# A change to a kernel

A Trainium2 kernel in Tile for eight cores. Each change is traced through the code before it is run; then its result is given, and at the end why.

## The reference

~~~python
import jax, jax.numpy as jnp
from jax import lax
import numpy as np
D_MODEL = 1024
BATCH = 1
SEQ = 512
DEPTH = 1
CHUNK = 64
LEFT_CHUNKS = 8
HEAD_DIM = 64
N_HEADS_A = 8
N_HEADS_B = 8
WIDTH_A = N_HEADS_A * HEAD_DIM
WIDTH_B = N_HEADS_B * HEAD_DIM
MAX_REL = 128
N_REL = 2 * MAX_REL + 1
QUERY_BLOCK = 128
D_FF = 2816
CONV_WIDTH = 3
IN_WIDTH = 3 * WIDTH_A + 3 * WIDTH_B + 2 * D_MODEL
EPS = 1e-6
kernel_name = "hybrid_chunked_stickbreaking_convglu_block"
def rms_norm(x, gain):
    xf = x.astype(jnp.float32)
    y = xf * lax.rsqrt(jnp.mean(xf * xf, axis=-1, keepdims=True) + EPS)
    return (y * gain.astype(jnp.float32)).astype(x.dtype)
def chunked_attention(q, k, v, q_gain, k_gain, rel_bias):
    b, s, h, dh = q.shape
    nc = s // CHUNK
    band = (LEFT_CHUNKS + 1) * CHUNK
    q = rms_norm(q, q_gain)
    k = rms_norm(k, k_gain)
    qc = q.reshape(b, nc, CHUNK, h, dh)
    pad = ((0, 0), (LEFT_CHUNKS * CHUNK, 0), (0, 0), (0, 0))
    kp = jnp.pad(k, pad).reshape(b, nc + LEFT_CHUNKS, CHUNK, h, dh)
    vp = jnp.pad(v, pad).reshape(b, nc + LEFT_CHUNKS, CHUNK, h, dh)
    kb = jnp.concatenate([kp[:, i:i + nc] for i in range(LEFT_CHUNKS + 1)], axis=2)
    vb = jnp.concatenate([vp[:, i:i + nc] for i in range(LEFT_CHUNKS + 1)], axis=2)
    scores = jnp.einsum('bnqhd,bnkhd->bnhqk', qc, kb).astype(jnp.float32) * (dh ** -0.5)
    r = jnp.arange(CHUNK)[:, None]
    key_off = jnp.arange(band)[None, :] - LEFT_CHUNKS * CHUNK
    rel = r - key_off
    idx = jnp.clip(rel, -MAX_REL, MAX_REL) + MAX_REL
    bias = rel_bias[:, idx].astype(jnp.float32)
    valid = (jnp.arange(nc)[:, None] * CHUNK + key_off) >= 0
    scores = jnp.where(valid[None, :, None, None, :], scores + bias[None, None], -jnp.inf)
    probs = jax.nn.softmax(scores, axis=-1).astype(v.dtype)
    out = jnp.einsum('bnhqk,bnkhd->bnqhd', probs, vb)
    return out.reshape(b, s, h * dh)
def stick_breaking_attention(q, k, v):
    b, s, h, dh = q.shape
    nb = s // QUERY_BLOCK
    kh = k.transpose(0, 2, 1, 3)
    vh = v.transpose(0, 2, 1, 3)
    qblocks = q.transpose(0, 2, 1, 3).reshape(b, h, nb, QUERY_BLOCK, dh).transpose(2, 0, 1, 3, 4)
    key_pos = jnp.arange(s)
    def block(args):
        qb, blk = args
        z = jnp.einsum('bhqd,bhkd->bhqk', qb, kh).astype(jnp.float32) * (dh ** -0.5)
        q_pos = blk * QUERY_BLOCK + jnp.arange(QUERY_BLOCK)
        causal = key_pos[None, :] < q_pos[:, None]
        log_keep = jnp.where(causal, -jax.nn.softplus(z), 0.0)
        log_after = lax.cumsum(log_keep, axis=3, reverse=True) - log_keep
        w = jnp.where(causal, jnp.exp(jax.nn.log_sigmoid(z) + log_after), 0.0)
        return jnp.einsum('bhqk,bhkd->bhqd', w.astype(vh.dtype), vh)
    out = lax.map(block, (qblocks, jnp.arange(nb)))
    return out.transpose(1, 0, 3, 2, 4).reshape(b, s, h * dh)
def conv_glu(x, w_up, conv_w, conv_b, w_down):
    hid = x @ w_up
    hid = lax.conv_general_dilated(
        hid, conv_w[:, None, :], window_strides=(1,),
        padding=((CONV_WIDTH - 1, 0),),
        dimension_numbers=('NWC', 'WIO', 'NWC'),
        feature_group_count=2 * D_FF) + conv_b
    gate, up = hid[..., :D_FF], hid[..., D_FF:]
    return (jax.nn.silu(gate) * up) @ w_down
def setup_float32(seed: int = 0) -> dict:
    key = jax.random.key(0)
    ks = jax.random.split(key, 16)
    f32 = jnp.float32
    nrm = lambda k, shape, scale: jax.random.normal(k, shape, f32) * scale
    return {
        "x": nrm(ks[0], (BATCH, SEQ, D_MODEL), 1.0),
        "norm1_g": 1.0 + nrm(ks[1], (DEPTH, D_MODEL), 0.02),
        "w_in": nrm(ks[2], (DEPTH, D_MODEL, IN_WIDTH), D_MODEL ** -0.5),
        "q_norm_g": 1.0 + nrm(ks[3], (DEPTH, HEAD_DIM), 0.02),
        "k_norm_g": 1.0 + nrm(ks[4], (DEPTH, HEAD_DIM), 0.02),
        "rel_bias": nrm(ks[5], (DEPTH, N_HEADS_A, N_REL), 0.2),
        "w_branch_a": nrm(ks[6], (DEPTH, WIDTH_A, D_MODEL), WIDTH_A ** -0.5),
        "w_branch_b": nrm(ks[7], (DEPTH, WIDTH_B, D_MODEL), WIDTH_B ** -0.5),
        "w_out": nrm(ks[8], (DEPTH, D_MODEL, D_MODEL), D_MODEL ** -0.5),
        "norm2_g": 1.0 + nrm(ks[9], (DEPTH, D_MODEL), 0.02),
        "w_ffn_up": nrm(ks[10], (DEPTH, D_MODEL, 2 * D_FF), D_MODEL ** -0.5),
        "ffn_conv_w": nrm(ks[11], (DEPTH, CONV_WIDTH, 2 * D_FF), CONV_WIDTH ** -0.5),
        "ffn_conv_b": nrm(ks[12], (DEPTH, 2 * D_FF), 0.01),
        "w_ffn_down": nrm(ks[13], (DEPTH, D_FF, D_MODEL), D_FF ** -0.5),
    }
def reference_float32(x, norm1_g, w_in, q_norm_g, k_norm_g, rel_bias, w_branch_a, w_branch_b,
              w_out, norm2_g, w_ffn_up, ffn_conv_w, ffn_conv_b, w_ffn_down):
    b, s, _ = x.shape
    o1 = 3 * WIDTH_A
    o2 = o1 + 3 * WIDTH_B
    for l in range(DEPTH):
        hn = rms_norm(x, norm1_g[l])
        proj = hn @ w_in[l]
        qa, ka, va = [proj[..., i * WIDTH_A:(i + 1) * WIDTH_A].reshape(b, s, N_HEADS_A, HEAD_DIM)
                      for i in range(3)]
        qb, kb, vb = [proj[..., o1 + i * WIDTH_B:o1 + (i + 1) * WIDTH_B].reshape(b, s, N_HEADS_B, HEAD_DIM)
                      for i in range(3)]
        gate_a = proj[..., o2:o2 + D_MODEL]
        gate_b = proj[..., o2 + D_MODEL:o2 + 2 * D_MODEL]
        out_a = chunked_attention(qa, ka, va, q_norm_g[l], k_norm_g[l], rel_bias[l])
        out_b = stick_breaking_attention(qb, kb, vb)
        mixed = (jax.nn.sigmoid(gate_a) * (out_a @ w_branch_a[l])
                 + jax.nn.sigmoid(gate_b) * (out_b @ w_branch_b[l]))
        x = x + mixed @ w_out[l]
        x = x + conv_glu(rms_norm(x, norm2_g[l]), w_ffn_up[l], ffn_conv_w[l],
                         ffn_conv_b[l], w_ffn_down[l])
    return x
_drawn_inputs = setup_float32
def setup_float32(seed=0):
    import zlib
    import numpy as np
    out = dict(_drawn_inputs(seed))
    spreads = {}
    factors = {'norm1_g': 5.496,
     'q_norm_g': 8.0,
     'k_norm_g': 8.0,
     'rel_bias': 4.946,
     'norm2_g': 3.915,
     'ffn_conv_b': 8.0}
    for name, (base, spread) in spreads.items():
        noise = np.random.default_rng([zlib.crc32(name.encode()), seed]).standard_normal(out[name].shape)
        drawn = base * np.exp(spread * noise) if base else spread * noise
        out[name] = __import__('jax').numpy.asarray(drawn.astype(out[name].dtype))
    for name, factor in factors.items():
        out[name] = (out[name] * factor).astype(out[name].dtype)
    return out
def setup_inputs():
    return {k: jnp.asarray(v).astype(jnp.bfloat16) for k, v in setup_float32(0).items()}
def reference(**inputs):
    out = reference_float32(**{k: v.astype(jnp.float32) for k, v in inputs.items()})
    return jax.tree.map(lambda v: v.astype(jnp.bfloat16), out)
~~~

## The kernel

This version passes the check below.

~~~python
from concourse import mybir
import concourse.bass as bass
ACT = mybir.ActivationFunctionType
V = mybir.AluOpType
BF = mybir.dt.bfloat16
F32 = mybir.dt.float32
F32R = mybir.dt.float32r
I32 = mybir.dt.int32
AXX = mybir.AxisListType.X
G8 = [list(range(8))]
KO = (0, 4, 1, 5, 2, 6, 3, 7)
NEG = -30000.0
EPS = 1e-6
FT = (128, 128, 96)
def input_shard_spec():
    return {}
def kernel(tc, ins, outs):
    E = mybir.EngineType
    with (
        tc.sbuf_pool(name="sb", bufs=1) as sb,
        tc.psum_pool(name="pa", bufs=4) as pa_,
        tc.psum_pool(name="pc", bufs=2) as pc_,
        tc.psum_pool(name="pg", bufs=1) as pg_,
        tc.psum_pool(name="pp", bufs=1) as pp_,
        tc.tile_pool(name="dr", bufs=1, space=bass.MemoryType.DRAM) as dr,
        tc.manual_schedule(engines={E.PE, E.Activation, E.DVE, E.SP}),
    ):
        body(tc, ins, outs, sb, {"a": pa_, "c": pc_, "g": pg_, "p": pp_}, dr)
def body(tc, ins, outs, sb, pools, dr):
    nc = tc.nc
    def ps(tag, shape, dt=F32):
        return pools[tag].tile(shape, dt, name="ps" + tag, tag="ps" + tag)
    def rsqrt_steps(v, y, a):
        nc.vector.tensor_scalar(out=y.bitcast(I32), in0=v.bitcast(I32), scalar1=-0.5,
                                scalar2=float(0x5F1FFFF9), op0=V.mult, op1=V.add)
        nc.vector.scalar_tensor_tensor(out=a, in0=y, scalar=0.81433713, in1=y, op0=V.mult, op1=V.mult)
        nc.vector.tensor_tensor(out=a, in0=a, in1=v, op=V.mult)
        nc.vector.scalar_tensor_tensor(out=a, in0=a, scalar=-2.16239176, in1=a, op0=V.add, op1=V.mult)
        nc.vector.scalar_tensor_tensor(out=y, in0=a, scalar=2.10235001, in1=y, op0=V.add, op1=V.mult)
    def copy(out, in_, **kw):
        nc.scalar.activation(out=out, in_=in_, func=ACT.Copy, **kw)
    x = [sb.tile([128, 1024], BF, name=f"x{t}", tag=f"x{t}") for t in range(4)]
    for t in range(4):
        nc.sync.dma_start(out=x[t][:], in_=ins["x"][0, 128 * t:128 * t + 128, :])
    st1 = sb.tile([8, 128], BF, name="st1")
    nc.scalar.dma_start(out=st1[:], in_=ins["norm1_g"][0].rearrange("(k p) -> k p", p=128))
    pid = nc.sync.partition_id()
    wsrc = ins["w_in"][0].rearrange("(t p) (j hf) -> p t j hf", p=128, hf=512)
    wq = [sb.tile([128, 6, 64], BF, name=f"wq{k}") for k in range(8)]
    for k in KO:
        nc.sync.dma_start(out=wq[k][:], in_=wsrc[:, k, 0:6, bass.ds(pid * 64, 64)])
    rbd = dr.tile([1, 512], BF, name="rbd")
    nc.sync.dma_start(out=rbd[:, 0:257], in_=ins["rel_bias"][0, bass.ds(pid, 1), :])
    nc.sync.dma_start(out=rbd[:, 257:512].unsqueeze(2),
                      in_=ins["rel_bias"][0, bass.ds(pid, 1), 256:257].unsqueeze(1).to_broadcast([1, 255, 1]))
    wg = sb.tile([128, 8, 256], BF, name="wg", tag="wg")
    gsrc = ins["w_in"][0, :, bass.ds(3072 + pid * 256, 256)].rearrange("(t p) f -> p t f", p=128)
    for c in range(2):
        nc.sync.dma_start(out=wg[:, 4 * c:4 * c + 4, :], in_=gsrc[:, 4 * c:4 * c + 4, :])
    st2 = sb.tile([10, 128], BF, name="st2")
    nc.gpsimd.memset(st2[:], 0.0)
    nc.sync.dma_start(out=st2[8:9, 0:64], in_=ins["q_norm_g"][0:1, :])
    nc.sync.dma_start(out=st2[9:10, 0:64], in_=ins["k_norm_g"][0:1, :])
    nc.sync.dma_start(out=st2[0:8, :], in_=ins["norm2_g"][0].rearrange("(k p) -> k p", p=128))
    xo = sb.tile([64, 1024], BF, name="xo")
    nc.sync.dma_start(out=xo[:], in_=ins["x"][0, bass.ds(pid * 64, 64), :])
    hk = sb.tile([128, 384], BF, name="hk")
    rap = rbd[:]
    nc.sync.dma_start(out=hk[:], in_=bass.AP(rap.tensor, rap.offset + 1, [[1, 128], [1, 384]]))
    wab = sb.tile([128, 8, 1024], BF, name="wab")
    for c in range(2):
        nc.sync.dma_start(out=wab[0:64, 4 * c:4 * c + 4, :],
                          in_=ins["w_branch_a"][0, 256 * c:256 * c + 256, :].rearrange("(h f) d -> f h d", f=64))
        nc.sync.dma_start(out=wab[64:128, 4 * c:4 * c + 4, :],
                          in_=ins["w_branch_b"][0, 256 * c:256 * c + 256, :].rearrange("(h f) d -> f h d", f=64))
    cw = sb.tile([8, 352], BF, name="cw")
    for hf in range(2):
        nc.sync.dma_start(out=cw[4 * hf:4 * hf + 3, :], in_=ins["ffn_conv_w"][0, :, bass.ds(pid * 352 + 2816 * hf, 352)])
        nc.sync.dma_start(out=cw[4 * hf + 3:4 * hf + 4, :], in_=ins["ffn_conv_b"][0:1, bass.ds(pid * 352 + 2816 * hf, 352)])
    wo = sb.tile([128, 8, 1024], BF, name="wo")
    for c in range(4):
        nc.sync.dma_start(out=wo[:, 2 * c:2 * c + 2, :],
                          in_=ins["w_out"][0, 256 * c:256 * c + 256, :].rearrange("(k p) d -> p k d", p=128))
    wu = [sb.tile([128, 2, 736], BF, name=f"wu{c}") for c in range(4)]
    for c in range(4):
        nc.gpsimd.memset(wu[c][:, :, 704:736], 0.0)
        for hf in range(2):
            nc.sync.dma_start(
                out=wu[c][:, :, 352 * hf:352 * hf + 352],
                in_=ins["w_ffn_up"][0, 256 * c:256 * c + 256, bass.ds(pid * 352 + 2816 * hf, 352)].rearrange(
                    "(k p) f -> p k f", p=128))
    zb = sb.tile([128, 512], BF, name="zb")
    nc.vector.memset(zb[:], 0.0)
    def warm(n, tag):
        junk = ps(tag, [128, 512])
        for _ in range(n):
            nc.tensor.matmul(junk[:], zb[:, 0:128], zb[:], start=True, stop=True)
    idf = sb.tile([128, 128], F32, name="idf")
    nc.gpsimd.memset(idf[:], 0.0)
    nc.gpsimd.affine_select(out=idf[:], in_=idf[:], compare_op=V.not_equal, fill=1.0, base=0,
                            pattern=[[-1, 128]], channel_multiplier=1)
    idb = sb.tile([128, 128], BF, name="idb")
    nc.vector.tensor_copy(out=idb[:], in_=idf[:])
    trif = sb.tile([128, 128], F32, name="trif")
    nc.gpsimd.memset(trif[:], -1.0)
    nc.gpsimd.affine_select(out=trif[:], in_=trif[:], compare_op=V.is_ge, fill=0.0, base=0,
                            pattern=[[-1, 128]], channel_multiplier=1)
    onef = sb.tile([128, 128], F32, name="onef")
    nc.gpsimd.memset(onef[:], 1.0)
    jb = sb.tile([128, 128], BF, name="jb")
    nc.gpsimd.memset(jb[:], 0.0)
    nc.gpsimd.affine_select(out=jb[:], in_=jb[:], compare_op=V.not_equal, fill=1.0, base=-127,
                            pattern=[[1, 128]], channel_multiplier=1)
    mkb = sb.tile([128, 128], BF, name="mkb")
    nc.gpsimd.memset(mkb[:], 0.0)
    nc.gpsimd.affine_select(out=mkb[:], in_=mkb[:], compare_op=V.is_gt, fill=NEG, base=0,
                            pattern=[[1, 128]], channel_multiplier=-1)
    epst = sb.tile([128, 1], F32, name="epst")
    nc.gpsimd.memset(epst[:], EPS)
    oneb = sb.tile([128, 64], BF, name="oneb")
    nc.gpsimd.memset(oneb[:], 1.0)
    warm(6, "p")
    spw = sb.tile([1, 1], F32, name="spw")
    nc.scalar.activation(out=spw[:], in_=zb[0:1, 0:1], func=ACT.Softplus)
    ssx = sb.tile([128, 4], F32, name="ssx")
    sqj = [sb.tile([128, 1024], BF, name=f"sqj{i}") for i in range(2)]
    xT = [sb.tile([128, 512], F32R, name=f"xT{k}", tag=f"xT{k}") for k in range(8)]
    g1 = sb.tile([128, 8], F32, name="g1")
    pts = [ps(tag, [128, 4, 256], BF) for tag in ("c", "c", "g", "p")]
    def xtr(t):
        for k in range(8):
            nc.tensor.transpose(pts[2 * (t // 2) + k // 4][:, k % 4, 128 * (t % 2):128 * (t % 2) + 128],
                                x[t][:, 128 * k:128 * k + 128], idb[:])
    def xev(h):
        s = slice(256 * h, 256 * h + 256)
        for k in range(8):
            src = pts[2 * h + k // 4][:, k % 4, :]
            if k < 4:
                nc.vector.tensor_scalar(out=xT[k][:, s], in0=src, scalar1=g1[:, k:k + 1], scalar2=None, op0=V.mult)
            else:
                copy(xT[k][:, s], src, scale=g1[:, k:k + 1])
    def xsq(t):
        nc.scalar.activation(out=sqj[0][:], in_=x[t][:], func=ACT.Square, accum_out=ssx[:, t:t + 1])
    pcc = ps("a", [128, 8], BF)
    nc.tensor.transpose(pcc[:], st1[:], idb[0:8, 0:8])
    nc.vector.tensor_copy(out=g1[:], in_=pcc[:])
    xsq(0)
    xtr(0)
    xtr(1)
    tri = sb.tile([128, 128], F32R, name="tri")
    nc.vector.tensor_copy(out=tri[:], in_=trif[:])
    neg1 = sb.tile([128, 128], F32R, name="neg1")
    nc.vector.tensor_scalar(out=neg1[:], in0=onef[:], scalar1=-1.0, scalar2=None, op0=V.mult)
    xev(0)
    xtr(2)
    xtr(3)
    xev(1)
    xsq(1)
    xsq(2)
    nc.vector.tensor_tensor_reduce(out=sqj[1][:], in0=x[3][:], in1=x[3][:], op0=V.mult, op1=V.add, scale=1.0,
                                   scalar=0.0, accum_out=ssx[:, 3:4])
    wqf = [sb.tile([128, 3, 2, 64], F32R, name=f"wqf{k}") for k in range(8)]
    for i, k in enumerate(KO):
        eng = nc.vector if i in (5, 7) else nc.gpsimd
        eng.tensor_copy(out=wqf[k][:].rearrange("p j a f -> p a j f"),
                        in_=wq[k][:].rearrange("p (a j) f -> p a j f", a=2))
    msx = sb.tile([128, 4], F32, name="msx")
    rstd = sb.tile([128, 4], F32, name="rstd")
    rstdt = sb.tile([128, 4], F32, name="rstdt")
    emx = sb.tile([128, 4], F32, name="emx")
    nc.vector.tensor_scalar(out=msx[:], in0=ssx[:], scalar1=1.0 / 1024, scalar2=EPS, op0=V.mult, op1=V.add)
    rsqrt_steps(msx[:], rstd[:], rstdt[:])
    nc.vector.tensor_scalar(out=emx[:], in0=msx[:], scalar1=EPS, scalar2=None, op0=V.mult)
    acc = [ps("a", [128, 3, 2, 64]) for t in range(4)]
    def proj(t, k):
        nc.tensor.matmul(acc[t][:].rearrange("p j a f -> p (j a f)"), xT[k][:, 128 * t:128 * t + 128],
                         wqf[k][:].rearrange("p j a f -> p (j a f)"), start=k == KO[0], stop=k == KO[7])
    for k in KO[:6]:
        for t in range(4):
            proj(t, k)
    def proj_tail(t):
        for k in KO[6:]:
            proj(t, k)
    qkb = [sb.tile([128, 2, 64], F32, name=f"qkb{t}") for t in range(4)]
    qka = [sb.tile([128, 2, 64], F32, name=f"qka{t}") for t in range(4)]
    qks = [sb.tile([128, 2, 64], F32, name=f"qks{t}") for t in range(4)]
    vv = [sb.tile([128, 2, 64], BF, name=f"vv{t}") for t in range(4)]
    ssq = sb.tile([128, 4, 2], F32, name="ssq")
    jnk = [sb.tile([128, 64], F32, name=f"jnk{t}") for t in range(8)]
    qT = sb.tile([128, 512], F32R, name="qT")
    kT = sb.tile([128, 512], F32R, name="kT")
    pq = ps("c", [128, 512])
    pk = ps("c", [128, 512])
    def ssq_k(t):
        nc.vector.tensor_tensor_reduce(out=jnk[t][:], in0=qka[t][:, 1, :], in1=qka[t][:, 1, :], op0=V.mult,
                                       op1=V.add, scale=1.0, scalar=0.0, accum_out=ssq[:, t, 1:2])
    def vcopy(t):
        copy(vv[t][:], acc[t][:, 2], scale=rstd[:, t:t + 1])
    def btr(t):
        nc.tensor.transpose(pq[64:128, 128 * t:128 * t + 128], qkb[t][:, 0, :], idf[:])
        nc.tensor.transpose(pk[64:128, 128 * t:128 * t + 128], qkb[t][:, 1, :], idf[:])
    for t in range(4):
        proj_tail(t)
        nc.vector.tensor_scalar(out=qkb[t][:], in0=acc[t][:, 0:2, 1, :], scalar1=rstd[:, t:t + 1], scalar2=None,
                                op0=V.mult)
        copy(qka[t][:], acc[t][:, 0:2, 0, :])
        nc.scalar.activation(out=jnk[4 + t][:], in_=acc[t][:, 0, 0, :], func=ACT.Square, accum_out=ssq[:, t, 0:1])
        if t == 2:
            btr(0)
    for t in range(1, 4):
        btr(t)
    pc2 = ps("g", [128, 10], BF)
    nc.tensor.transpose(pc2[:], st2[:], idb[0:10, 0:10])
    c2 = sb.tile([128, 10], F32, name="c2")
    kg = sb.tile([64, 1], F32, name="kg")
    ssq_k(0)
    ssq_k(1)
    ssq_k(2)
    ssq_k(3)
    copy(qT[64:128, :], pq[64:128, :])
    copy(kT[64:128, :], pk[64:128, :], scale=0.125)
    nc.vector.tensor_copy(out=c2[:], in_=pc2[:])
    val = sb.tile([128, 8], F32, name="val")
    rsa = sb.tile([128, 8], F32, name="rsa")
    rsat = sb.tile([128, 8], F32, name="rsat")
    nc.vector.scalar_tensor_tensor(out=val[:].rearrange("p (t j) -> p t j", j=2), in0=ssq[:], scalar=1.0 / 64,
                                   in1=emx[:].unsqueeze(2).to_broadcast([128, 4, 2]), op0=V.mult, op1=V.add)
    one = sb.tile([128, 128], F32R, name="one")
    nc.gpsimd.tensor_copy(out=one[:], in_=onef[:])
    onem = sb.tile([128, 128], BF, name="onem")
    nc.gpsimd.memset(onem[:], 1.0 / 1024)
    wgf = sb.tile([128, 8, 256], F32R, name="wgf", tag="wgf")
    dg = sb.tile([128, 4, 128], F32R, name="dg")
    nc.gpsimd.tensor_copy(out=wgf[:, 0:2, :], in_=wg[:, 0:2, :])
    for t in range(4):
        nc.gpsimd.tensor_scalar(out=dg[:, t, :], in0=idf[:], scalar1=rstd[:, t:t + 1], scalar2=None, op0=V.mult)
    for k in range(2, 8, 2):
        nc.gpsimd.tensor_copy(out=wgf[:, k:k + 2, :], in_=wg[:, k:k + 2, :])
    gt = sb.tile([128, 2, 512], BF, name="gt")
    gsc = sb.tile([128, 2, 512], F32, name="gsc", tag="gsc")
    pgs = []
    def gate_mm(c, k0, k1):
        if k0 == 0:
            pgs.append(zt[0] if c else ps("g", [128, 512]))
        for k in range(k0, k1):
            nc.tensor.matmul(pgs[c][:], wgf[:, k, 128 * c:128 * c + 128], xT[k][:], start=k == 0, stop=k == 7)
    def gate_tanh(c):
        nc.scalar.activation(out=gt[:, c, :], in_=gsc[:, c, :], func=ACT.Tanh, scale=0.5)
    pb = ps("p", [128, 512])
    for c, h0 in enumerate((256, 256, 128, 0)):
        nc.tensor.matmul(pb[:, 128 * c:128 * c + 128], hk[:, h0:h0 + 128], jb[:], start=True, stop=True)
    zt = []
    gate_mm(0, 0, 1)
    spt = [sb.tile([128, 512], F32R, name=f"spt{kt}", tag=f"spt{kt}") for kt in range(4)]
    for t in range(4):
        vcopy(t)
    for kt in range(4):
        n = 512 - 128 * kt
        z = ps("a", [128, 512])
        zt.append(z)
        nc.tensor.matmul(z[:, 0:n], kT[64:128, 128 * kt:128 * kt + 128], qT[64:128, 128 * kt:512],
                         start=True, stop=False, skip_group_check=True)
        nc.tensor.matmul(z[:, 0:128], idb[:], mkb[:], start=False, stop=True, skip_group_check=True)
        nc.scalar.activation(out=spt[kt][:, 0:n], in_=z[:, 0:n], func=ACT.Softplus)
    exw = sb.tile([1, 1], F32, name="exw")
    nc.scalar.activation(out=exw[:], in_=spt[3][0:1, 0:1].bitcast(F32), func=ACT.Exp, scale=-1.0)
    rsqrt_steps(val[:], rsa[:], rsat[:])
    nc.vector.scalar_tensor_tensor(out=kg[:], in0=c2[0:64, 8:9], scalar=-0.125, in1=c2[0:64, 9:10],
                                   op0=V.mult, op1=V.mult)
    for t in range(4):
        nc.vector.tensor_tensor(out=qks[t][:], in0=qka[t][:],
                                in1=rsa[:, 2 * t:2 * t + 2].unsqueeze(2).to_broadcast([128, 2, 64]), op=V.mult)
    bm = sb.tile([128, 512], F32, name="bm")
    nc.vector.tensor_scalar(out=bm[:], in0=pb[:], scalar1=-1.0, scalar2=None, op0=V.mult)
    nc.gpsimd.memset(bm[0:64, 448:512], -NEG)
    def cums(jt):
        m = 512 - 128 * jt
        for kt in range(jt + 1):
            n = 512 - 128 * kt
            nc.tensor.matmul(zt[kt][:, n - m:n], (tri if jt == kt else neg1)[:], spt[jt][:, 0:m],
                             start=False, stop=True, skip_group_check=True)
    cums(0)
    for t in range(4):
        nc.tensor.transpose(pk[0:64, 128 * t:128 * t + 128], qks[t][:, 1, :], idf[:])
        nc.tensor.transpose(pq[0:64, 128 * t:128 * t + 128], qks[t][:, 0, :], idf[:])
    cums(1)
    cums(2)
    cums(3)
    rbc = sb.tile([128, 512], F32, name="rbc")
    prb = ps("p", [128, 512])
    nc.tensor.matmul(prb[:], one[:], dg[:].rearrange("p t f -> p (t f)"), start=True, stop=True)
    wT = [sb.tile([128, 512], BF, name=f"wT{kt}", tag=f"wT{kt}") for kt in range(4)]
    def bexp(kt):
        n = 512 - 128 * kt
        nc.scalar.activation(out=wT[kt][:, 0:n], in_=zt[kt][:, 0:n], func=ACT.Exp)
    nc.vector.tensor_scalar(out=kT[0:64, :], in0=pk[0:64, :], scalar1=kg[:, 0:1], scalar2=None, op0=V.mult)
    nc.vector.tensor_copy(out=qT[0:64, 256:512], in_=pq[0:64, 256:512])
    nc.vector.tensor_copy(out=qT[0:64, 0:256], in_=pq[0:64, 0:256])
    for kt in range(4):
        bexp(kt)
    nc.vector.tensor_copy(out=rbc[:], in_=prb[:])
    gate_mm(0, 1, 4)
    ptile = sb.tile([128, 4, 512], BF, name="ptile")
    nmx = sb.tile([128, 4], F32, name="nmx")
    sme = sb.tile([128, 4], F32, name="sme")
    rsm = sb.tile([128, 4], F32, name="rsm")
    pT = [sb.tile([128, qt + 1, 128], BF, name=f"pT{qt}") for qt in range(4)]
    sc = {}
    def scores(qt):
        n = 128 * (qt + 1)
        s = sc[qt] = ps("c", [128, 512]) if qt > 1 else zt[2 - qt]
        nc.tensor.matmul(s[:, 0:n], qT[0:64, 128 * qt:128 * qt + 128], kT[0:64, 0:n], start=True, stop=True)
    sa = [sb.tile([128, 512], F32, name=f"sa{qt}", tag=f"spt{qt}") for qt in range(4)]
    def amax(qt):
        n = 128 * (qt + 1)
        nc.vector.tensor_tensor_reduce(out=sa[qt][:, 0:n], in0=bm[:, 512 - n:512], in1=sc[qt][:, 0:n], op0=V.add,
                                       op1=V.min, scale=1.0, scalar=3.0e38, accum_out=nmx[:, qt:qt + 1])
    def aexp(qt):
        n = 128 * (qt + 1)
        nc.scalar.activation(out=ptile[:, qt, 0:n], in_=sa[qt][:, 0:n], func=ACT.Exp, bias=nmx[:, qt:qt + 1],
                             scale=-1.0, accum_out=sme[:, qt:qt + 1])
    def anorm(qt):
        n = 128 * (qt + 1)
        nc.vector.reciprocal(out=rsm[:, qt:qt + 1], in_=sme[:, qt:qt + 1])
        nc.vector.tensor_scalar(out=ptile[:, qt, 0:n], in0=ptile[:, qt, 0:n], scalar1=rsm[:, qt:qt + 1],
                                scalar2=None, op0=V.mult)
    ppt = {}
    def ptr(qt):
        for kt in range(qt + 1):
            nc.tensor.transpose(ppt[qt][:, kt, :], ptile[:, qt, 128 * kt:128 * kt + 128], idb[:])
    def pcopy(qt):
        nc.vector.tensor_copy(out=pT[qt][:], in_=ppt[qt][:])
    oab = sb.tile([128, 512], BF, name="oab")
    scores(3)
    scores(2)
    scores(1)
    scores(0)
    amax(3)
    aexp(3)
    amax(2)
    aexp(2)
    amax(1)
    aexp(1)
    amax(0)
    aexp(0)
    gate_mm(0, 4, 8)
    pob = zt[3]
    for kt in range(4):
        nc.tensor.matmul(pob[64:128, 128 * kt:512], vv[kt][:, 1, :], wT[kt][:, 0:512 - 128 * kt],
                         start=kt == 0, stop=kt == 3, skip_group_check=True)
    copy(oab[64:128, :], pob[64:128, :])
    ppt[3] = ps("c", [128, 4, 128], BF)
    ppt[2] = ps("c", [128, 3, 128], BF)
    ppt10 = ps("c", [128, 3, 128], BF)
    ppt[1] = ppt10[:, 0:2]
    ppt[0] = ppt10[:, 2:3]
    anorm(3)
    gate_mm(1, 0, 2)
    ptr(3)
    anorm(2)
    gate_mm(1, 2, 4)
    ptr(2)
    pcopy(3)
    anorm(1)
    anorm(0)
    gate_mm(1, 4, 6)
    ptr(1)
    pcopy(2)
    ptr(0)
    pcopy(1)
    pcopy(0)
    gate_mm(1, 6, 8)
    poa = zt[2]
    for qt in (3, 2, 1, 0):
        for kt in range(qt + 1):
            nc.tensor.matmul(poa[0:64, 128 * qt:128 * qt + 128], vv[kt][:, 0, :],
                             pT[qt][:, kt, :], start=kt == 0, stop=kt == qt)
    copy(oab[0:64, :], poa[0:64, :])
    nc.vector.tensor_tensor(out=gsc[:, 0, :], in0=pgs[0][:], in1=rbc[:], op=V.mult)
    gate_tanh(0)
    nc.vector.tensor_tensor(out=gsc[:, 1, :], in0=pgs[1][:], in1=rbc[:], op=V.mult)
    gate_tanh(1)
    oar = sb.tile([128, 8, 64], BF, name="oar")
    with tc.collective(replica_groups=G8, shared_outs=[oar[:]], sems=1, stream="e1") as cc:
        (r,) = cc.sems
        i = cc.remote_dma_broadcast_einops(oar[:], oab[:], remote_sem=r, rearrange="R p (S f) -> S p R f")
        cc.wait_inc(r, i, acquire=[oar[:]])
    gtr = sb.tile([128, 8, 2, 64], BF, name="gtr")
    with tc.collective(replica_groups=G8, shared_outs=[gtr[:]], sems=1, stream="e0") as cc:
        (r,) = cc.sems
        i = cc.remote_dma_broadcast_einops(gtr[:], gt[:], remote_sem=r, rearrange="R p c (S f) -> S p R c f")
        cc.wait_inc(r, i, acquire=[gtr[:]])
    gta = gtr[:].rearrange("p r c f -> p (r c) f")
    pxo = ps("p", [128, 8, 64], BF)
    for k in range(8):
        nc.tensor.transpose(pxo[:, k, :], xo[:, 128 * k:128 * k + 128], idb[0:64, 0:64])
    pcw = ps("g", [128, 3, 8], BF)
    cst = sb.tile([128, 3, 8], F32, name="cst")
    for j in range(3):
        nc.tensor.transpose(pcw[0:FT[j], j, :], cw[:, 128 * j:128 * j + FT[j]], idb[0:8, 0:8])
    xoT = sb.tile([128, 8, 64], F32, name="xoT")
    nc.vector.tensor_copy(out=xoT[:], in_=pxo[:])
    for j in range(3):
        nc.vector.tensor_copy(out=cst[0:FT[j], j, :], in_=pcw[0:FT[j], j, :])
    eqw = sb.tile([1, 1], F32, name="eqw")
    nc.scalar.activation(out=eqw[:], in_=epst[0:1, :], func=ACT.Sqrt)
    wd = [sb.tile([FT[j], 8, 512], BF, name=f"wd{j}") for j in range(3)]
    wdsrc = ins["w_ffn_down"][0].rearrange("(r f) d -> f r d", f=352)
    def load_wd(j, c):
        nc.sync.dma_start(out=wd[j][:, 4 * c:4 * c + 4, :],
                          in_=wdsrc[128 * j:128 * j + FT[j], 4 * c:4 * c + 4, bass.ds((pid % 2) * 512, 512)])
    for j, c in [(0, 0), (0, 1)]:
        nc.gpsimd.tensor_copy(out=wd[j][:, 4 * c, 0:1], in_=oar[0:FT[j], 0, 0:1])
        load_wd(j, c)
    def wscale(k):
        nc.vector.tensor_scalar(out=wu[k // 2][:, k % 2, 0:704], in0=wu[k // 2][:, k % 2, 0:704],
                                scalar1=c2[:, k:k + 1], scalar2=None, op0=V.mult)
    for k in range(4):
        wscale(k)
    mxa = sb.tile([128, 8, 64], BF, name="mxa")
    mxb = sb.tile([128, 8, 64], BF, name="mxb")
    mx = sb.tile([128, 8, 64], BF, name="mx")
    for g in range(2):
        pba = ps("a", [128, 4, 64])
        pbb = ps("a", [128, 4, 64])
        for j in range(4):
            jj = 4 * g + j
            for h in range(8):
                nc.tensor.matmul(pba[:, j, :], wab[0:64, h, 128 * jj:128 * jj + 128], oar[0:64, h, :],
                                 start=h == 0, stop=h == 7)
                nc.tensor.matmul(pbb[:, j, :], wab[64:128, h, 128 * jj:128 * jj + 128], oar[64:128, h, :],
                                 start=h == 0, stop=h == 7)
        s = slice(4 * g, 4 * g + 4)
        nc.vector.scalar_tensor_tensor(out=mxa[:, s, :], in0=gta[:, 4 * g:4 * g + 4, :], scalar=1.0, in1=pba[:],
                                       op0=V.add, op1=V.mult)
        nc.vector.scalar_tensor_tensor(out=mxb[:, s, :], in0=gta[:, 8 + 4 * g:12 + 4 * g, :], scalar=1.0, in1=pbb[:],
                                       op0=V.add, op1=V.mult)
        nc.vector.tensor_tensor(out=mx[:, s, :], in0=mxa[:, s, :], in1=mxb[:, s, :], op=V.add)
    for k in range(4, 6):
        wscale(k)
    po = [ps("c", [128, 4, 64]) for g in range(2)]
    for kh in range(2):
        for j in range(8):
            for k in range(4 * kh, 4 * kh + 4):
                nc.tensor.matmul(po[j // 4][:, j % 4, :], wo[:, k, 128 * j:128 * j + 128], mx[:, k, :],
                                 start=k == 0 and j % 4 == 0, stop=k == 7, skip_group_check=True)
    x1b = [sb.tile([128, 4, 64], BF, name=f"x1b{g}") for g in range(2)]
    x1s = sb.tile([128, 4, 64], BF, name="x1s")
    sq1 = sb.tile([128, 8, 64], BF, name="sq1")
    x1r = sb.tile([128, 2, 8, 256], BF, name="x1r", tag="wgf")
    rsr = sb.tile([128, 8, 64], BF, name="rsr")
    pms = ps("g", [128, 64])
    for g in range(2):
        s = slice(4 * g, 4 * g + 4)
        nc.vector.scalar_tensor_tensor(out=x1b[g][:], in0=po[g][:], scalar=0.5, in1=xoT[:, s, :],
                                       op0=V.mult, op1=V.add)
        nc.scalar.activation(out=sq1[:, s, :], in_=x1b[g][:], func=ACT.Square)
        for k in range(4 * g, 4 * g + 4):
            nc.tensor.matmul(pms[:], onem[:], sq1[:, k, :], start=k == 0, stop=k == 7)
    warm(9, "p")
    for k in range(6, 8):
        wscale(k)
    rms = sb.tile([128, 64], F32, name="rms")
    rs2 = sb.tile([128, 64], BF, name="rs2")
    nc.scalar.activation(out=rms[:], in_=pms[:], func=ACT.Sqrt, bias=epst[:, 0:1])
    with nc.allow_low_precision("1/rms travels as bf16"):
        nc.vector.reciprocal(out=rs2[:], in_=rms[:])
    nc.vector.tensor_copy(out=x1s[:], in_=x1b[1][:])
    siw = sb.tile([1, 1], F32, name="siw")
    nc.scalar.activation(out=siw[:], in_=rms[0:1, 0:1], func=ACT.Silu)
    def gather(dst, src, stream):
        with tc.collective(replica_groups=G8, shared_outs=[dst], sems=1, stream=stream) as cc:
            (r,) = cc.sems
            i = cc.remote_dma_broadcast_einops(dst, src, remote_sem=r, repeat="R p f -> S p R f")
            cc.wait_inc(r, i, acquire=[dst])
    gather(x1r[:, 0], x1b[0][:].rearrange("p k f -> p (k f)"), "e20")
    gather(rsr[:], rs2[:], "e2r")
    gather(x1r[:, 1], x1s[:].rearrange("p k f -> p (k f)"), "e21")
    h2 = [sb.tile([128, 8, 64], BF, name=f"h2{k}", tag=f"xT{k}") for k in range(8)]
    for k in range(8):
        eng = nc.gpsimd if k in (3, 7) else nc.vector
        kk = k % 4
        eng.tensor_tensor(out=h2[k][:], in0=x1r[:, k // 4, :, 64 * kk:64 * kk + 64], in1=rsr[:], op=V.mult)
    for j, c in [(1, 0), (1, 1), (2, 0), (2, 1)]:
        nc.gpsimd.tensor_copy(out=wd[j][:, 4 * c, 0:1], in_=x1r[0:FT[j], 1, 0, 0:1])
        load_wd(j, c)
    actr = [sb.tile([FT[j], 8, 128], BF, name=f"actr{j}", tag=f"x{j}") for j in range(3)]
    dpid = nc.vector.partition_id()
    res = sb.tile([128, 4, 2, 64], BF, name="res")
    pd = [None, None]
    on = [sb.tile([128, 256], BF, name=f"on{c}") for c in range(2)]
    hps = []
    def up(j):
        hp = [ps("a", [128, 512]), ps("a", [128, 512])]
        hps.append(hp)
        for ks in ((0, 4), (4, 8)) if j == 0 else ((0, 8),):
            for hf in range(2):
                for k in range(*ks):
                    up_mm(hp[hf][:], j, hf, k, slice(0, 512))
    def up_mm(dst, j, hf, k, s):
        c0 = 352 * hf + 128 * j
        nc.tensor.matmul(dst, wu[k // 2][:, k % 2, c0:c0 + 128], h2[k][:].rearrange("p r f -> p (r f)")[:, s],
                         start=k == 0, stop=k == 7)
    def taps(j, hf, src, t0, t1, h0, yf, yo):
        f = FT[j]
        w = lambda i: cst[0:f, j, 4 * hf + i:4 * hf + i + 1]
        nc.scalar.activation(out=yf[0:f, t0:t1], in_=src[0:f, t0 - h0:t1 - h0], func=ACT.Identity,
                             scale=w(2), bias=w(3))
        a = max(t0, 1)
        nc.vector.scalar_tensor_tensor(out=yf[0:f, a:t1], in0=src[0:f, a - 1 - h0:t1 - 1 - h0], scalar=w(1),
                                       in1=yf[0:f, a:t1], op0=V.mult, op1=V.add)
        a = max(t0, 2)
        if yo is not yf and t0 == 0:
            nc.gpsimd.tensor_copy(out=yo[0:f, 0:2], in_=yf[0:f, 0:2])
        nc.vector.scalar_tensor_tensor(out=yo[0:f, a:t1], in0=src[0:f, a - 2 - h0:t1 - 2 - h0], scalar=w(0),
                                       in1=yf[0:f, a:t1], op0=V.mult, op1=V.add)
    def yf_tile(j, hf):
        return sb.tile([128, 512], F32, name=f"yf{hf}{j}", tag=f"spt{2 * hf + j % 2}")
    def silu(j, y):
        sg = sb.tile([128, 512], BF, name=f"sg{j}", tag=f"wT{j}")
        nc.scalar.activation(out=sg[0:FT[j], :], in_=y[0:FT[j], :], func=ACT.Silu)
        return sg
    def at_tile(j):
        return sb.tile([FT[j], 4, 2, 128], BF, name=f"at{j}")
    def glu(j, at, sg, u, g0, g1, both):
        def v(t):
            r = t[0:FT[j], 128 * g0:128 * g1].rearrange("p (g t) -> p g t", t=128)
            return r.unsqueeze(2).to_broadcast([FT[j], g1 - g0, 2, 128]) if both else r
        nc.vector.tensor_tensor(out=at[:, g0:g1] if both else at[:, g0:g1, 0, :], in0=v(sg), in1=v(u), op=V.mult)
    def exchange(j, at):
        with tc.collective(replica_groups=G8, shared_outs=[actr[j][:]], sems=1, stream=f"e3{j}") as cc:
            (r,) = cc.sems
            i = cc.remote_dma_broadcast_einops(actr[j][:], at[:].rearrange("p g h t -> p (g h t)"), remote_sem=r,
                                               rearrange="R p (S f) -> S p R f")
            cc.wait_inc(r, i, acquire=[actr[j][:]])
    def down(j, c):
        for r8 in range(8):
            nc.tensor.matmul(pd[c][:], actr[j][:, r8, :], wd[j][:, r8, 256 * c:256 * c + 256],
                             start=False, stop=j == 2 and r8 == 7, skip_group_check=True)
    for j in range(2):
        up(j)
        if j == 0:
            nc.vector.tensor_copy(
                out=res[:].rearrange("p k r f -> p r k f"),
                in_=x1r[:].rearrange("p c r q -> p (c r q)")[:, bass.ds((dpid % 2) * 2048 + (dpid // 2) * 512, 512)]
                .rearrange("p (r k f) -> p r k f", r=2, k=4))
        y = yf_tile(j, 0)
        taps(j, 0, hps[j][0], 0, 512, 0, y, y)
        yf = yf_tile(j, 1)
        u = sb.tile([128, 512], BF, name=f"yb{j}")
        taps(j, 1, hps[j][1], 0, 512, 0, yf, u)
        sg = silu(j, y)
        at = at_tile(j)
        glu(j, at, sg, u, 0, 4, False)
        nc.gpsimd.tensor_copy(out=at[:, :, 1, :], in_=at[:, :, 0, :])
        exchange(j, at)
    h0 = ps("a", [128, 512])
    for k in range(8):
        up_mm(h0[:], 2, 0, k, slice(0, 512))
    h1 = [ps("a", [128, 258]) for _ in range(2)]
    for i, s in enumerate((slice(0, 256), slice(254, 512))):
        for k in range(8):
            up_mm(h1[i][:, 0:s.stop - s.start], 2, 1, k, s)
    y = yf_tile(2, 0)
    yf = yf_tile(2, 1)
    u = sb.tile([128, 512], BF, name="yb2")
    at = at_tile(2)
    taps(2, 0, h0, 0, 512, 0, y, y)
    taps(2, 1, h1[0], 0, 256, 0, yf, u)
    taps(2, 1, h1[1], 256, 512, 254, yf, u)
    sg = silu(2, y)
    glu(2, at, sg, u, 0, 2, True)
    glu(2, at, sg, u, 2, 4, True)
    exchange(2, at)
    for c in range(2):
        pd[c] = ps("c", [128, 256])
        for k in range(2):
            nc.tensor.matmul(pd[c][:, 128 * k:128 * k + 128], res[:, 2 * c + k].rearrange("p r f -> p (r f)"), idb[:],
                             start=k == 0, stop=False, skip_group_check=True)
    for j in range(3):
        for c in range(2):
            down(j, c)
    ot = outs[0][0].rearrange("(g p) (h f) -> p g h f", p=128, h=2)
    for c in range(2):
        if c == 0:
            nc.vector.tensor_copy(out=on[c][:], in_=pd[c][:])
        else:
            copy(on[c][:], pd[c][:])
        onr = sb.tile([128, 8, 256], BF, name=f"onr{c}", tag=("gsc", "wg")[c])
        gather(onr[:], on[c][:], f"e4{c}")
        ov = onr[:].rearrange("p (g h) f -> p g h f", h=2)
        for hf in range(2):
            nc.sync.dma_start(out=ot[:, :, hf, 256 * c:256 * c + 256], in_=ov[:, :, hf, :])
~~~

## The check

Each version is built for the chip and then run in the instruction-level simulator with its race detector on. The run must end, and the outputs must be finite and agree with the reference within bounds. A version can fail by a data race, a semaphore race, a deadlock, NaN or inf, wrong values, a read of memory that it has not written, or a refusal by the build. The simulator fills memory that was never written with NaN and refuses most reads of bytes that still belong to an earlier tile. Tile gives a tile its slot at its first write; tiles of one tag take their slots in the order in which the code first writes them, while other ready work may be reordered; a deadlock over slots is found when the kernel is built.

## Change 1, to the kernel above

~~~diff
--- before.py
+++ after.py
@@ -78,17 +78,22 @@
         nc.sync.dma_start(out=cw[4 * hf:4 * hf + 3, :], in_=ins["ffn_conv_w"][0, :, bass.ds(pid * 352 + 2816 * hf, 352)])
         nc.sync.dma_start(out=cw[4 * hf + 3:4 * hf + 4, :], in_=ins["ffn_conv_b"][0:1, bass.ds(pid * 352 + 2816 * hf, 352)])
     wo = sb.tile([128, 8, 1024], BF, name="wo")
-    for c in range(4):
+    def load_wo(c):
         nc.sync.dma_start(out=wo[:, 2 * c:2 * c + 2, :],
                           in_=ins["w_out"][0, 256 * c:256 * c + 256, :].rearrange("(k p) d -> p k d", p=128))
+    load_wo(0)
+    load_wo(1)
     wu = [sb.tile([128, 2, 736], BF, name=f"wu{c}") for c in range(4)]
-    for c in range(4):
-        nc.gpsimd.memset(wu[c][:, :, 704:736], 0.0)
+    def load_wu(c):
         for hf in range(2):
             nc.sync.dma_start(
                 out=wu[c][:, :, 352 * hf:352 * hf + 352],
                 in_=ins["w_ffn_up"][0, 256 * c:256 * c + 256, bass.ds(pid * 352 + 2816 * hf, 352)].rearrange(
                     "(k p) f -> p k f", p=128))
+    for c in range(4):
+        nc.gpsimd.memset(wu[c][:, :, 704:736], 0.0)
+    load_wu(0)
+    load_wu(1)
     zb = sb.tile([128, 512], BF, name="zb")
     nc.vector.memset(zb[:], 0.0)
     def warm(n, tag):
@@ -225,35 +230,35 @@
     rsat = sb.tile([128, 8], F32, name="rsat")
     nc.vector.scalar_tensor_tensor(out=val[:].rearrange("p (t j) -> p t j", j=2), in0=ssq[:], scalar=1.0 / 64,
                                    in1=emx[:].unsqueeze(2).to_broadcast([128, 4, 2]), op0=V.mult, op1=V.add)
-    one = sb.tile([128, 128], F32R, name="one")
-    nc.gpsimd.tensor_copy(out=one[:], in_=onef[:])
     onem = sb.tile([128, 128], BF, name="onem")
     nc.gpsimd.memset(onem[:], 1.0 / 1024)
     wgf = sb.tile([128, 8, 256], F32R, name="wgf", tag="wgf")
-    dg = sb.tile([128, 4, 128], F32R, name="dg")
-    nc.gpsimd.tensor_copy(out=wgf[:, 0:2, :], in_=wg[:, 0:2, :])
-    for t in range(4):
-        nc.gpsimd.tensor_scalar(out=dg[:, t, :], in0=idf[:], scalar1=rstd[:, t:t + 1], scalar2=None, op0=V.mult)
-    for k in range(2, 8, 2):
+    for k in range(0, 8, 2):
         nc.gpsimd.tensor_copy(out=wgf[:, k:k + 2, :], in_=wg[:, k:k + 2, :])
+    rsh = sb.tile([128, 4], F32, name="rsh")
+    nc.gpsimd.tensor_scalar(out=rsh[:], in0=rstd[:], scalar1=0.5, scalar2=None, op0=V.mult)
+    gtt = [sb.tile([128, 256], BF, name=f"gtt{t}") for t in range(4)]
     gt = sb.tile([128, 2, 512], BF, name="gt")
-    gsc = sb.tile([128, 2, 512], F32, name="gsc", tag="gsc")
-    pgs = []
-    def gate_mm(c, k0, k1):
-        if k0 == 0:
-            pgs.append(zt[0] if c else ps("g", [128, 512]))
+    pgs = [None, None]
+    def gate_mm(t, k0, k1):
         for k in range(k0, k1):
-            nc.tensor.matmul(pgs[c][:], wgf[:, k, 128 * c:128 * c + 128], xT[k][:], start=k == 0, stop=k == 7)
-    def gate_tanh(c):
-        nc.scalar.activation(out=gt[:, c, :], in_=gsc[:, c, :], func=ACT.Tanh, scale=0.5)
+            nc.tensor.matmul(pgs[t // 2][:, 256 * (t % 2):256 * (t % 2) + 256], xT[k][:, 128 * t:128 * t + 128],
+                             wgf[:, k, :], start=k == 0, stop=k == 7, skip_group_check=True)
+    def gate_tanh(t):
+        nc.scalar.activation(out=gtt[t][:], in_=pgs[t // 2][:, 256 * (t % 2):256 * (t % 2) + 256], func=ACT.Tanh,
+                             scale=rsh[:, t:t + 1])
+    def gate_tr(t):
+        for c in range(2):
+            nc.tensor.transpose(pgt[:, c, 128 * t:128 * t + 128], gtt[t][:, 128 * c:128 * c + 128], idb[:])
     pb = ps("p", [128, 512])
     for c, h0 in enumerate((256, 256, 128, 0)):
         nc.tensor.matmul(pb[:, 128 * c:128 * c + 128], hk[:, h0:h0 + 128], jb[:], start=True, stop=True)
     zt = []
-    gate_mm(0, 0, 1)
     spt = [sb.tile([128, 512], F32R, name=f"spt{kt}", tag=f"spt{kt}") for kt in range(4)]
     for t in range(4):
         vcopy(t)
+    pgs[0] = ps("g", [128, 512])
+    gate_mm(0, 0, 5)
     for kt in range(4):
         n = 512 - 128 * kt
         z = ps("a", [128, 512])
@@ -279,16 +284,13 @@
             n = 512 - 128 * kt
             nc.tensor.matmul(zt[kt][:, n - m:n], (tri if jt == kt else neg1)[:], spt[jt][:, 0:m],
                              start=False, stop=True, skip_group_check=True)
-    cums(0)
     for t in range(4):
         nc.tensor.transpose(pk[0:64, 128 * t:128 * t + 128], qks[t][:, 1, :], idf[:])
         nc.tensor.transpose(pq[0:64, 128 * t:128 * t + 128], qks[t][:, 0, :], idf[:])
+    cums(0)
     cums(1)
     cums(2)
     cums(3)
-    rbc = sb.tile([128, 512], F32, name="rbc")
-    prb = ps("p", [128, 512])
-    nc.tensor.matmul(prb[:], one[:], dg[:].rearrange("p t f -> p (t f)"), start=True, stop=True)
     wT = [sb.tile([128, 512], BF, name=f"wT{kt}", tag=f"wT{kt}") for kt in range(4)]
     def bexp(kt):
         n = 512 - 128 * kt
@@ -296,19 +298,20 @@
     nc.vector.tensor_scalar(out=kT[0:64, :], in0=pk[0:64, :], scalar1=kg[:, 0:1], scalar2=None, op0=V.mult)
     nc.vector.tensor_copy(out=qT[0:64, 256:512], in_=pq[0:64, 256:512])
     nc.vector.tensor_copy(out=qT[0:64, 0:256], in_=pq[0:64, 0:256])
-    for kt in range(4):
-        bexp(kt)
-    nc.vector.tensor_copy(out=rbc[:], in_=prb[:])
-    gate_mm(0, 1, 4)
     ptile = sb.tile([128, 4, 512], BF, name="ptile")
     nmx = sb.tile([128, 4], F32, name="nmx")
     sme = sb.tile([128, 4], F32, name="sme")
     rsm = sb.tile([128, 4], F32, name="rsm")
     pT = [sb.tile([128, qt + 1, 128], BF, name=f"pT{qt}") for qt in range(4)]
     sc = {}
+    s10 = ps("p", [128, 384])
     def scores(qt):
         n = 128 * (qt + 1)
-        s = sc[qt] = ps("c", [128, 512]) if qt > 1 else zt[2 - qt]
+        if qt > 1:
+            s = ps("c", [128, 512])
+        else:
+            s = s10[:, 0:256] if qt else s10[:, 256:384]
+        sc[qt] = s
         nc.tensor.matmul(s[:, 0:n], qT[0:64, 128 * qt:128 * qt + 128], kT[0:64, 0:n], start=True, stop=True)
     sa = [sb.tile([128, 512], F32, name=f"sa{qt}", tag=f"spt{qt}") for qt in range(4)]
     def amax(qt):
@@ -335,15 +338,17 @@
     scores(2)
     scores(1)
     scores(0)
-    amax(3)
-    aexp(3)
-    amax(2)
-    aexp(2)
-    amax(1)
-    aexp(1)
-    amax(0)
-    aexp(0)
-    gate_mm(0, 4, 8)
+    bexp(0)
+    bexp(1)
+    for i, qt in enumerate((3, 2, 1, 0)):
+        amax(qt)
+        aexp(qt)
+        if i < 2:
+            bexp(i + 2)
+    gate_mm(0, 5, 8)
+    gate_mm(1, 0, 8)
+    gate_tanh(0)
+    gate_tanh(1)
     pob = zt[3]
     for kt in range(4):
         nc.tensor.matmul(pob[64:128, 128 * kt:512], vv[kt][:, 1, :], wT[kt][:, 0:512 - 128 * kt],
@@ -354,32 +359,36 @@
     ppt10 = ps("c", [128, 3, 128], BF)
     ppt[1] = ppt10[:, 0:2]
     ppt[0] = ppt10[:, 2:3]
+    pgs[1] = zt[0]
     anorm(3)
-    gate_mm(1, 0, 2)
+    gate_mm(2, 0, 3)
     ptr(3)
     anorm(2)
-    gate_mm(1, 2, 4)
+    gate_mm(2, 3, 5)
     ptr(2)
     pcopy(3)
     anorm(1)
     anorm(0)
-    gate_mm(1, 4, 6)
+    gate_mm(2, 5, 8)
     ptr(1)
     pcopy(2)
     ptr(0)
     pcopy(1)
     pcopy(0)
-    gate_mm(1, 6, 8)
+    gate_mm(3, 0, 5)
     poa = zt[2]
     for qt in (3, 2, 1, 0):
         for kt in range(qt + 1):
             nc.tensor.matmul(poa[0:64, 128 * qt:128 * qt + 128], vv[kt][:, 0, :],
                              pT[qt][:, kt, :], start=kt == 0, stop=kt == qt)
     copy(oab[0:64, :], poa[0:64, :])
-    nc.vector.tensor_tensor(out=gsc[:, 0, :], in0=pgs[0][:], in1=rbc[:], op=V.mult)
-    gate_tanh(0)
-    nc.vector.tensor_tensor(out=gsc[:, 1, :], in0=pgs[1][:], in1=rbc[:], op=V.mult)
-    gate_tanh(1)
+    gate_mm(3, 5, 8)
+    gate_tanh(2)
+    gate_tanh(3)
+    pgt = ps("p", [128, 2, 512], BF)
+    for t in range(4):
+        gate_tr(t)
+    nc.vector.tensor_copy(out=gt[:], in_=pgt[:])
     oar = sb.tile([128, 8, 64], BF, name="oar")
     with tc.collective(replica_groups=G8, shared_outs=[oar[:]], sems=1, stream="e1") as cc:
         (r,) = cc.sems
@@ -409,9 +418,13 @@
     def load_wd(j, c):
         nc.sync.dma_start(out=wd[j][:, 4 * c:4 * c + 4, :],
                           in_=wdsrc[128 * j:128 * j + FT[j], 4 * c:4 * c + 4, bass.ds((pid % 2) * 512, 512)])
-    for j, c in [(0, 0), (0, 1)]:
-        nc.gpsimd.tensor_copy(out=wd[j][:, 4 * c, 0:1], in_=oar[0:FT[j], 0, 0:1])
-        load_wd(j, c)
+    for c in (2, 3):
+        nc.gpsimd.tensor_copy(out=wo[:, 2 * c, 0:1], in_=oar[:, 0, 0:1])
+        load_wo(c)
+    for c in (2, 3):
+        nc.gpsimd.tensor_copy(out=wu[c][:, 0, 0:1], in_=oar[:, 0, 0:1])
+        nc.gpsimd.tensor_copy(out=wu[c][:, 0, 352:353], in_=oar[:, 0, 0:1])
+        load_wu(c)
     def wscale(k):
         nc.vector.tensor_scalar(out=wu[k // 2][:, k % 2, 0:704], in0=wu[k // 2][:, k % 2, 0:704],
                                 scalar1=c2[:, k:k + 1], scalar2=None, op0=V.mult)
@@ -436,8 +449,6 @@
         nc.vector.scalar_tensor_tensor(out=mxb[:, s, :], in0=gta[:, 8 + 4 * g:12 + 4 * g, :], scalar=1.0, in1=pbb[:],
                                        op0=V.add, op1=V.mult)
         nc.vector.tensor_tensor(out=mx[:, s, :], in0=mxa[:, s, :], in1=mxb[:, s, :], op=V.add)
-    for k in range(4, 6):
-        wscale(k)
     po = [ps("c", [128, 4, 64]) for g in range(2)]
     for kh in range(2):
         for j in range(8):
@@ -445,7 +456,6 @@
                 nc.tensor.matmul(po[j // 4][:, j % 4, :], wo[:, k, 128 * j:128 * j + 128], mx[:, k, :],
                                  start=k == 0 and j % 4 == 0, stop=k == 7, skip_group_check=True)
     x1b = [sb.tile([128, 4, 64], BF, name=f"x1b{g}") for g in range(2)]
-    x1s = sb.tile([128, 4, 64], BF, name="x1s")
     sq1 = sb.tile([128, 8, 64], BF, name="sq1")
     x1r = sb.tile([128, 2, 8, 256], BF, name="x1r", tag="wgf")
     rsr = sb.tile([128, 8, 64], BF, name="rsr")
@@ -457,15 +467,14 @@
         nc.scalar.activation(out=sq1[:, s, :], in_=x1b[g][:], func=ACT.Square)
         for k in range(4 * g, 4 * g + 4):
             nc.tensor.matmul(pms[:], onem[:], sq1[:, k, :], start=k == 0, stop=k == 7)
-    warm(9, "p")
-    for k in range(6, 8):
+    warm(5, "p")
+    for k in range(4, 6):
         wscale(k)
     rms = sb.tile([128, 64], F32, name="rms")
     rs2 = sb.tile([128, 64], BF, name="rs2")
     nc.scalar.activation(out=rms[:], in_=pms[:], func=ACT.Sqrt, bias=epst[:, 0:1])
     with nc.allow_low_precision("1/rms travels as bf16"):
         nc.vector.reciprocal(out=rs2[:], in_=rms[:])
-    nc.vector.tensor_copy(out=x1s[:], in_=x1b[1][:])
     siw = sb.tile([1, 1], F32, name="siw")
     nc.scalar.activation(out=siw[:], in_=rms[0:1, 0:1], func=ACT.Silu)
     def gather(dst, src, stream):
@@ -474,14 +483,16 @@
             i = cc.remote_dma_broadcast_einops(dst, src, remote_sem=r, repeat="R p f -> S p R f")
             cc.wait_inc(r, i, acquire=[dst])
     gather(x1r[:, 0], x1b[0][:].rearrange("p k f -> p (k f)"), "e20")
+    gather(x1r[:, 1], x1b[1][:].rearrange("p k f -> p (k f)"), "e21")
     gather(rsr[:], rs2[:], "e2r")
-    gather(x1r[:, 1], x1s[:].rearrange("p k f -> p (k f)"), "e21")
+    for k in range(6, 8):
+        wscale(k)
     h2 = [sb.tile([128, 8, 64], BF, name=f"h2{k}", tag=f"xT{k}") for k in range(8)]
     for k in range(8):
         eng = nc.gpsimd if k in (3, 7) else nc.vector
         kk = k % 4
         eng.tensor_tensor(out=h2[k][:], in0=x1r[:, k // 4, :, 64 * kk:64 * kk + 64], in1=rsr[:], op=V.mult)
-    for j, c in [(1, 0), (1, 1), (2, 0), (2, 1)]:
+    for j, c in [(0, 0), (0, 1), (1, 0), (1, 1), (2, 0), (2, 1)]:
         nc.gpsimd.tensor_copy(out=wd[j][:, 4 * c, 0:1], in_=x1r[0:FT[j], 1, 0, 0:1])
         load_wd(j, c)
     actr = [sb.tile([FT[j], 8, 128], BF, name=f"actr{j}", tag=f"x{j}") for j in range(3)]
@@ -496,7 +507,12 @@
         for ks in ((0, 4), (4, 8)) if j == 0 else ((0, 8),):
             for hf in range(2):
                 for k in range(*ks):
-                    up_mm(hp[hf][:], j, hf, k, slice(0, 512))
+                    if j == 0:
+                        c0 = 352 * hf
+                        nc.tensor.matmul(hp[hf][:], wu[k // 2][:, k % 2, c0:c0 + 128],
+                                         x1r[:, k // 4, :, 64 * (k % 4):64 * (k % 4) + 64], start=k == 0, stop=k == 7)
+                    else:
+                        up_mm(hp[hf][:], j, hf, k, slice(0, 512))
     def up_mm(dst, j, hf, k, s):
         c0 = 352 * hf + 128 * j
         nc.tensor.matmul(dst, wu[k // 2][:, k % 2, c0:c0 + 128], h2[k][:].rearrange("p r f -> p (r f)")[:, s],
@@ -544,6 +560,11 @@
                 out=res[:].rearrange("p k r f -> p r k f"),
                 in_=x1r[:].rearrange("p c r q -> p (c r q)")[:, bass.ds((dpid % 2) * 2048 + (dpid // 2) * 512, 512)]
                 .rearrange("p (r k f) -> p r k f", r=2, k=4))
+            for hf in range(2):
+                hs = sb.tile([128, 512], F32, name=f"hs{hf}")
+                nc.vector.tensor_tensor(out=hs[:], in0=hps[0][hf][:], in1=rsr[:].rearrange("p r f -> p (r f)"),
+                                        op=V.mult)
+                hps[0][hf] = hs
         y = yf_tile(j, 0)
         taps(j, 0, hps[j][0], 0, 512, 0, y, y)
         yf = yf_tile(j, 1)
~~~

### Trace

1. Hunks in order.
- `load_wo`, `load_wu`: chunks 0 and 1 load at the top; 2 and 3 move later.
- Gates: `one`, `dg`, `rbc`, `gsc` and `prb` go. `rsh`, `gtt` and token-major `gate_mm(t,k0,k1)` arrive, in `pgs[0]` (tag g) and `pgs[1]=zt[0]`.
- `cums(0)` follows the q/k transposes; the `bexp` calls mix with `aexp`.
- `s10` (tag p, 384 fp32) holds scores 1 and 0; `pgt` (tag p) takes the gate transposes.
- After `oar`: marker copies and loads for `wo` and `wu`, chunks 2 and 3. All six `wd` loads go after `x1r`.
- `wscale(4..7)` moves later, `x1s` goes, the gathers run e20, e21, e2r, and the warm count is 5.
- `up(0)` multiplies raw `x1r`; `hs` applies `rsr`.

2. Gate algebra. For t=0, `xT[k][:, 0:128]` is stationary and `wgf[:, k, :]` moving, so the output is 128 tokens by 256 features in columns 0:256. For t=3 the columns are 256:512 of `pgs[1]`. `scale=rsh[:, t:t + 1]` is 0.5·rstd per token, and tokens are now the partitions, so this equals the old product with `rbc` followed by scale 0.5. `rsh` is written by `nc.gpsimd.tensor_scalar(out=rsh[:]...` from `rstd`, SBUF only. `gate_tr(t)` puts feature block c at `pgt[:, c, 128t:...]`, the old layout of `gt`. `pgt` is 2·512·2 = 2048 bytes, one bank, with unit-step even bf16 runs.

3. Does a `start` destroy a partial sum? Group t=0 runs k=0..4, later k=5..7, and only then does `gate_mm(1, 0, 8)` start in the same bank. The Trainium skill's PSUM page says the first matmul's flag clears bits over the bank but leaves data, so finished columns survive. On `zt[0]`, t=2 runs 0–3, 3–5, 5–8 before t=3 starts. Nothing is open when the bits are cleared.

4. Tag g and tag a. `pgs[0]` replaces `pc2`, whose reader is `nc.vector.tensor_copy(out=c2[:], in_=pc2[:])`, earlier and not dependent on the gates. PE then runs five gate matmuls needing `wgf` 0..4; the gpsimd copies depend only on the `wg` load. `zt[0]` is overwritten by `gate_mm(2, 0, 3)` after `bexp(0)` is traced, so Tile orders the write after the read. `zt[1]` and `zt[2]` no longer hold scores; `poa = zt[2]` follows `bexp(2)` and `pob = zt[3]` follows `bexp(3)`.

5. Tag p: junk, `pts[3]`, `pb`, `s10`, `pgt`, `pxo`, junk. `pb` is last read by the `bm` scaling, earlier on VectorE than anything needing scores. `s10` is last read by `amax(0)`; `pgt` is first written after that, and `gt`'s copy frees it for `pxo`. Can VectorE read `s10[:, 0:256]` while PE writes 256:384? Both are slices of one tile, `scores(0)` is traced before `amax(1)`, and Tile serialises two engines on a bank.

6. Cycle search over in-order engines. PE: z matmuls, q/k transposes, cums 0..3, scores 3,2,1,0. The transposes need `qks`, which VectorE makes from `val` and `qka` without any cums. Scores need `kT` and `qT`, produced right after on VectorE. ScalarE: bexp 0, bexp 1, aexp 3, bexp 2, aexp 2, bexp 3, aexp 1, aexp 0, tanh 0, tanh 1. Every aexp needs an amax that waits only for scores; the tanhs need gate groups that PE issues before `pob`. `pob` waits for the `wT` tiles, already queued. In this stretch tag c is `pq`, `pk`, sc3, sc2, ppt3, ppt2, `ppt10`; the last waits for `pcopy(3)`, which precedes `anorm(1)` on VectorE and needs only `ptr(3)`. No cycle appears.

7. Late weights. For c=2, gpsimd writes `wo[:, 4, 0:1]`, and the DMA then overwrites all of `wo[:, 4:6, :]`; c=3 covers 6:8. PE reads k=4..7 later in program order. For `wu[2]` the markers at columns 0 and 352 lie inside the DMAs over 0:352 and 352:704; 704:736 keeps the memset zeros. `wscale(4)` and `wscale(5)` are traced after `load_wu(2)`, and 6 and 7 after `load_wu(3)`; `up` follows all. Each k in 0..7 is scaled once: `range(4)`, `range(4, 6)`, `range(6, 8)`. `wd[0]` loads now wait for `x1r`, well before `down`.

8. Gathers. `x1b[1]` is sent straight; its sole writer is the residual instruction, and it is not rewritten. Both halves of `x1r` still use separate streams with `acquire=[dst]`. Only order changes, identically on all cores.

9. `up(0)`. For k=0 the moving operand is `x1r[:, 0, :, 0:64]`, 8·64 = 512 columns with step 256 between runs; k=5 gives `x1r[:, 1, :, 64:128]`. These are raw values of the same slices that `h2` uses. `rsr` has the same value in every partition, since `onem` averages over all of them, so multiplying the result by `rsr` per token column equals normalising first. `hs` has one PSUM input and one SBUF input, legal on VectorE. `hps[0][hf] = hs` precedes `taps`. Does a 3-D moving operand fit a 2-D output? The counts agree at 512 and the partition is dim 0; a builder shape check is not printed.

10. Do both `hs` tiles share a slot? They carry distinct names and no `tag=`, as `x1b{g}` and `wu{c}` do while alive together; without `tag=` the name decides the tag, so two slots exist.

11. Space. Removed: `one` 512, `dg` 2048, `rbc` 2048, `x1s` 512 = 5120. Added: `gtt` 2048, `hs` 4096, `rsh` 32 = 6176. Net +1056. Bytes per partition, one slot per tag:
- inputs and weights through `wu`: 67008; constants from `zb` to `oneb`: 3456; `sqj`, `xT`, `tri`, `neg1`, `wqf`: 33792
- q/k/v and `jnk`: 13312; `onem`, `wgf`, `gtt`, `gt`, tag gsc: 16640
- `spt`, `bm`, `wT`, `ptile`, `pT`: 20992; `oab` to `xoT`: 6144; `wd`: 24576
- mix tiles: 3072; `x1b` to `rs2`: 3456; `res`, `on`: 2048; `hs`: 4096; `yb`, `at`: 9216; small padded tiles: about 800

The sum is about 208608, against about 208 KiB usable. It fits with roughly 4.3 KB left. Tag gsc is now only `onr0`, 4096 bytes.

12. Weighing. No step found a fault. The riskiest new access is the strided `x1r` moving operand with `hs` after it; the 512-column count and `in1=rsr[:].rearrange("p r f -> p (r f)")` close the values, leaving only an unprinted shape check. Next is the shared `s10` bank, closed by Tile's bank ordering. The forecast is a pass.

Verdict before the run: it passes the check (chance of passing: 80 in 100).

### Result

The version passed the check.

## Why change 1 passed

A near version produced NaN or inf:

~~~text
concourse.bass_interp.WorkerFailure: Worker process crashed during simulation: 1 (exit code 1), 2 (exit code 1), 3 (exit code 1), 4 (exit code 1), 5 (exit code 1), 6 (exit code 1), 7 (exit code 1), 8 (exit code 1)
Worker 1 raised bass_rust.NonfiniteError: dt.float32@psa_450_set:[[512, 128], [1, 384]]_acted has 2833 nonfinite elements, 5.763753255208334%
(The other workers' errors are in this exception's `raised`, and on stderr.)
~~~

From that version to this one (the hunks that bear on the fault; 6 others are left out):

~~~diff
--- before.py
+++ after.py
@@ -306,7 +305,12 @@
     pT = [sb.tile([128, qt + 1, 128], BF, name=f"pT{qt}") for qt in range(4)]
     sc = {}
+    s10 = ps("p", [128, 384])
     def scores(qt):
         n = 128 * (qt + 1)
-        s = sc[qt] = ps("c", [128, 512]) if qt > 1 else zt[2 - qt]
+        if qt > 1:
+            s = ps("c", [128, 512])
+        else:
+            s = s10[:, 0:256] if qt else s10[:, 256:384]
+        sc[qt] = s
         nc.tensor.matmul(s[:, 0:n], qT[0:64, 128 * qt:128 * qt + 128], kT[0:64, 0:n], start=True, stop=True)
     sa = [sb.tile([128, 512], F32, name=f"sa{qt}", tag=f"spt{qt}") for qt in range(4)]
@@ -342,6 +346,8 @@
         if i < 2:
             bexp(i + 2)
-    gate_mm(0, 0, 8)
+    gate_mm(0, 5, 8)
+    gate_mm(1, 0, 8)
     gate_tanh(0)
+    gate_tanh(1)
     pob = zt[3]
     for kt in range(4):
~~~

This version moves `bexp` behind the scores: `scores(3)` to `scores(0)` are traced first, then `bexp(0)`, `bexp(1)` and the loop with `bexp(i + 2)`. The log weights in `zt` must therefore outlive the scores. `s10 = ps("p", [128, 384])` secures that, since scores 1 and 0 get 256 + 128 fp32 columns, 1536 bytes, of a bank of their own.

The near version kept the late `bexp` but used `zt[2 - qt]`, so `scores(1)` wrote `zt[1][:, 0:256]` with `start=True` before `bexp(1)` took `Exp` of `zt[1][:, 0:384]`. The message shows an activation over 128 by 384 elements of a `psa` tile with a row step of 512, which is the width for kt=1; pairing it with `bexp(1)` is likely, as no line is named. 2833 of 49152 is 5.76%, and of the 32768 overwritten elements 8.6%. With both norm gains near 8, scores have a spread of about 64, so a tail that size passes fp32 exp's limit near 88.

Tile keeps the traced order of accesses that conflict, and in the near version the overwrite is traced before the read, so no wait can help. In the kernel before the change `for kt in range(4):` / `bexp(kt)` stood ahead of every score, which made the reuse safe. A chip run of either version: not run.

The trace in hindsight. The forecast was right. Step 4 decided it with "`zt[1]` and `zt[2]` no longer hold scores", but it did not say that the late `bexp` calls make this necessary, and step 12 ranked other accesses as riskier. One statement is false: step 6, "an amax that waits only for scores"; `amax` also reads `in0=bm[:, 512 - n:512]`, which is written earlier from `pb` and a Pool memset, and its output `sa` takes the slots of `spt`, whose readers (`cums` and `exw`) are all traced earlier, so no cycle follows. The byte sums of step 11 recount to 5120, 6176, +1056 and 208608. The result settles step 9's open shape check on the strided `x1r` operand, and the space. Step 9 left that check to an unprinted builder rule.

To carry over. When reads of a PSUM tile are moved later, check whether another result was being written into that tile after their old position; Tile keeps the traced order and will not restore overwritten values.
